# A deeper prefetch ring for the early modulation-weight units, with its semaphores, its counts and the place of the factor-row transfers

A Trainium2 kernel in raw Bass, reviewed for correctness before it was run.

## The reference

~~~python
import math
import jax, jax.numpy as jnp
from jax import lax
import numpy as np
D_MODEL = 1024
BATCH = 1
SEQ = 128
DEPTH = 2
DEC_BATCH = 1
DEC_SEQ = 512
PAST_LEN = 128
GRID_W = 64
CHUNK = 128
N_MIXERS = 2
N_A = (DEPTH + 1) // 2
N_B = DEPTH // 2
A_HEADS = 4
A_DV = D_MODEL // A_HEADS
A_DK = A_DV // 2
A_IN = 2 * A_HEADS * A_DK + 2 * A_HEADS * A_DV + 4 * A_HEADS
A_FBIAS_LO = 3.0
A_FBIAS_HI = 6.0
B_HEADS = 8
B_DK = D_MODEL // B_HEADS
B_DV = 2 * D_MODEL // B_HEADS
B_IN = 2 * B_HEADS * B_DK + 2 * B_HEADS * B_DV
B_DECAY_BASE = 5.0
ROPE_BASE = 10000.0
D_FF = ((8 * D_MODEL // 3 + 127) // 128) * 128
CONV_W = 3
EPS = 1e-6
kernel_name = 'hybrid_mlstm_retention_diffusion_step'
F32 = jnp.float32
def rmsnorm(x, g):
    xf = x.astype(F32)
    y = xf * lax.rsqrt(jnp.mean(xf * xf, axis=-1, keepdims=True) + EPS)
    return (y * g.astype(F32)).astype(x.dtype)
def head_norm(h, g):
    mu = jnp.mean(h, axis=-1, keepdims=True)
    var = jnp.mean(jnp.square(h - mu), axis=-1, keepdims=True)
    return (h - mu) * lax.rsqrt(var + EPS) * g.astype(F32)
def modulation(cond, w, b):
    mod = jax.nn.silu(cond) @ w + b
    return [m[:, None, :] for m in jnp.split(mod, 6, axis=-1)]
def flip_t(a):
    return jnp.flip(a, axis=2)
def to_chunks(a):
    nc = a.shape[2] // CHUNK
    a = a.reshape(a.shape[:2] + (nc, CHUNK) + a.shape[3:])
    return jnp.moveaxis(a, 2, 0)
def from_chunks(a):
    a = jnp.moveaxis(a, 0, 2)
    return a.reshape(a.shape[:2] + (a.shape[2] * a.shape[3],) + a.shape[4:])
def mlstm_scan(q, k, v, ig, lf, C0, n0, m0):
    causal = jnp.tril(jnp.ones((CHUNK, CHUNK), bool))
    def step(carry, xs):
        C, n, m = carry
        qj, kj, vj, ij, fj = xs
        a = jnp.cumsum(fj, axis=-1)
        g = a[..., -1]
        dmat = jnp.where(causal, a[..., :, None] - a[..., None, :] + ij[..., None, :], -jnp.inf)
        inter = m[..., None] + a
        m_q = jnp.maximum(inter, jnp.max(dmat, axis=-1))
        w_intra = jnp.exp(dmat - m_q[..., None])
        w_inter = jnp.exp(inter - m_q)
        s = jnp.einsum('bhld,bhsd->bhls', qj, kj) * w_intra
        num = jnp.einsum('bhls,bhsv->bhlv', s, vj) + w_inter[..., None] * jnp.einsum('bhld,bhdv->bhlv', qj, C)
        den = jnp.sum(s, axis=-1) + w_inter * jnp.einsum('bhld,bhd->bhl', qj, n)
        h = num / jnp.maximum(jnp.abs(den), jnp.exp(-m_q))[..., None]
        w_s = g[..., None] - a + ij
        m_new = jnp.maximum(m + g, jnp.max(w_s, axis=-1))
        ws = jnp.exp(w_s - m_new[..., None])
        dec = jnp.exp(m + g - m_new)
        kw = kj * ws[..., None]
        C_new = dec[..., None, None] * C + jnp.einsum('bhsd,bhsv->bhdv', kw, vj)
        n_new = dec[..., None] * n + jnp.sum(kw, axis=2)
        return (C_new, n_new, m_new), h
    xs = (to_chunks(q), to_chunks(k), to_chunks(v), to_chunks(ig), to_chunks(lf))
    (C, n, m), hs = lax.scan(step, (C0, n0, m0), xs)
    return from_chunks(hs), C, n, m
def mlstm_mixer(u, w_in, b_gate, g_norm, w_out, C0, n0, m0):
    B, T, _ = u.shape
    z = jnp.einsum('btd,de->bte', u, w_in).astype(F32)
    hk, hv = A_HEADS * A_DK, A_HEADS * A_DV
    q, k, v, o, gates = jnp.split(z, [hk, 2 * hk, 2 * hk + hv, 2 * hk + 2 * hv], axis=-1)
    q = q.reshape(B, T, A_HEADS, A_DK).transpose(0, 2, 1, 3)
    k = (k * (A_DK ** -0.5)).reshape(B, T, A_HEADS, A_DK).transpose(0, 2, 1, 3)
    v = v.reshape(B, T, A_HEADS, A_DV).transpose(0, 2, 1, 3)
    gates = (gates.reshape(B, T, 4, A_HEADS) + b_gate.astype(F32)).transpose(2, 0, 3, 1)
    ig_f, lf_f = gates[0], jax.nn.log_sigmoid(gates[1])
    ig_b, lf_b = gates[2], jax.nn.log_sigmoid(gates[3])
    C0, n0, m0 = C0.astype(F32), n0.astype(F32), m0.astype(F32)
    h_f, Cf, nf, mf = mlstm_scan(q, k, v, ig_f, lf_f, C0[:, 0], n0[:, 0], m0[:, 0])
    h_b, Cb, nb, mb = mlstm_scan(flip_t(q), flip_t(k), flip_t(v), flip_t(ig_b), flip_t(lf_b),
                                 C0[:, 1], n0[:, 1], m0[:, 1])
    h = head_norm((h_f + flip_t(h_b)).transpose(0, 2, 1, 3), g_norm)
    h = h.reshape(B, T, hv) * jax.nn.sigmoid(o)
    y = h.astype(u.dtype) @ w_out
    return y, jnp.stack([Cf, Cb], 1), jnp.stack([nf, nb], 1), jnp.stack([mf, mb], 1)
def axial_rope(x, rows, cols):
    half = x.shape[-1] // 2
    quarter = half // 2
    inv = ROPE_BASE ** (-jnp.arange(quarter, dtype=F32) / quarter)
    def rot(xp, pos):
        ang = pos.astype(F32)[:, None] * inv
        cos, sin = jnp.cos(ang)[:, None, :], jnp.sin(ang)[:, None, :]
        x1, x2 = xp[..., :quarter], xp[..., quarter:]
        return jnp.concatenate([x1 * cos - x2 * sin, x1 * sin + x2 * cos], axis=-1)
    return jnp.concatenate([rot(x[..., :half], rows), rot(x[..., half:], cols)], axis=-1)
def retention_scan(q, k, v, log_gamma, S0):
    idx = jnp.arange(CHUNK, dtype=F32)
    lg = log_gamma[:, None]
    tri = jnp.tril(jnp.ones((CHUNK, CHUNK), bool))
    diff = jnp.where(tri, idx[:, None] - idx[None, :], 0.0)
    decay_mat = jnp.where(tri, jnp.exp(diff[None] * lg[..., None]), 0.0)
    xi = jnp.exp((idx + 1.0) * lg)
    zeta = jnp.exp((CHUNK - 1.0 - idx) * lg)
    chunk_decay = jnp.exp(CHUNK * log_gamma)
    def step(S, xs):
        qj, kj, vj = xs
        s = jnp.einsum('bhld,bhsd->bhls', qj, kj) * decay_mat
        o = jnp.einsum('bhls,bhsv->bhlv', s, vj) + xi[..., None] * jnp.einsum('bhld,bhdv->bhlv', qj, S)
        S_new = chunk_decay[:, None, None] * S + jnp.einsum('bhsd,bhsv->bhdv', kj * zeta[..., None], vj)
        return S_new, o
    S, hs = lax.scan(step, S0, (to_chunks(q), to_chunks(k), to_chunks(v)))
    return from_chunks(hs), S
def retention_mixer(u, w_in, decay_exp, g_norm, w_out, S0, grid):
    B, T, _ = u.shape
    z = jnp.einsum('btd,de->bte', u, w_in).astype(F32)
    hk, hv = B_HEADS * B_DK, B_HEADS * B_DV
    q, k, v, gate = jnp.split(z, [hk, 2 * hk, 2 * hk + hv], axis=-1)
    q = q.reshape(B, T, B_HEADS, B_DK)
    k = (k * (B_DK ** -0.5)).reshape(B, T, B_HEADS, B_DK)
    if grid is not None:
        q = axial_rope(q, grid[0], grid[1])
        k = axial_rope(k, grid[0], grid[1])
    q, k = q.transpose(0, 2, 1, 3), k.transpose(0, 2, 1, 3)
    v = v.reshape(B, T, B_HEADS, B_DV).transpose(0, 2, 1, 3)
    log_gamma = jnp.log1p(-jnp.exp2(-decay_exp.astype(F32)))
    S0 = S0.astype(F32)
    h_f, S_f = retention_scan(q, k, v, log_gamma[0], S0[:, 0])
    h_b, S_b = retention_scan(flip_t(q), flip_t(k), flip_t(v), log_gamma[1], S0[:, 1])
    h = head_norm((h_f + flip_t(h_b)).transpose(0, 2, 1, 3), g_norm).reshape(B, T, hv)
    h = h * jax.nn.silu(gate)
    return h.astype(u.dtype) @ w_out, jnp.stack([S_f, S_b], 1)
def dwconv3(h, w, b):
    L = h.shape[-2]
    hp = jnp.pad(h, [(0, 0)] * (h.ndim - 2) + [(1, 1), (0, 0)])
    return hp[..., 0:L, :] * w[0] + hp[..., 1:L + 1, :] * w[1] + hp[..., 2:L + 2, :] * w[2] + b
def conv_ffn(u, w_up, conv_w, conv_b, w_down, grid):
    B, T, _ = u.shape
    h = u @ w_up
    if grid is None:
        h = dwconv3(h, conv_w, conv_b)
    else:
        n_rows = grid[2]
        h = dwconv3(h.reshape(B, n_rows, GRID_W, 2 * D_FF), conv_w, conv_b).reshape(B, T, 2 * D_FF)
    g, up = jnp.split(h, 2, axis=-1)
    return (jax.nn.gelu(g, approximate=True) * up) @ w_down
def trunk(x, cond, grid, st_C, st_n, st_m, st_S, norm_gain, ada_w, ada_b,
          ml_w_in, ml_b_gate, ml_norm, ml_w_out, ret_w_in, ret_decay, ret_norm, ret_w_out,
          ffn_w_up, ffn_conv, ffn_conv_b, ffn_w_down):
    Cs, ns, ms, Ss = [], [], [], []
    for i in range(DEPTH):
        sh1, sc1, g1, sh2, sc2, g2 = modulation(cond, ada_w[i], ada_b[i])
        u = rmsnorm(x, norm_gain[i, 0]) * (1 + sc1) + sh1
        j = i // N_MIXERS
        if i % N_MIXERS == 0:
            y, C, n, m = mlstm_mixer(u, ml_w_in[j], ml_b_gate[j], ml_norm[j], ml_w_out[j],
                                     st_C[:, j], st_n[:, j], st_m[:, j])
            Cs.append(C)
            ns.append(n)
            ms.append(m)
        else:
            y, S = retention_mixer(u, ret_w_in[j], ret_decay[j], ret_norm[j], ret_w_out[j], st_S[:, j], grid)
            Ss.append(S)
        x = x + g1 * rmsnorm(y, norm_gain[i, 1])
        u = rmsnorm(x, norm_gain[i, 2]) * (1 + sc2) + sh2
        f = conv_ffn(u, ffn_w_up[i], ffn_conv[i], ffn_conv_b[i], ffn_w_down[i], grid)
        x = x + g2 * rmsnorm(f, norm_gain[i, 3])
    return x, Cs, ns, ms, Ss
def setup_inputs(seed: int = 0) -> dict:
    key = jax.random.key(seed)
    ks = jax.random.split(key, 32)
    nrm = lambda k, shape, s: jax.random.normal(k, shape, F32) * s
    f_bias = jnp.linspace(A_FBIAS_LO, A_FBIAS_HI, A_HEADS, dtype=F32)
    b_gate = nrm(ks[10], (N_A, 4, A_HEADS), 0.1)
    b_gate = b_gate.at[:, 1].add(f_bias).at[:, 3].add(f_bias)
    decay = B_DECAY_BASE + jnp.arange(B_HEADS, dtype=F32) + nrm(ks[14], (N_B, 2, B_HEADS), 0.1)
    return {
        'x_prompt': nrm(ks[0], (BATCH, SEQ, D_MODEL), 1.0),
        'x_sample': nrm(ks[1], (DEC_BATCH, DEC_SEQ, D_MODEL), 1.0),
        'state_mlstm_C': nrm(ks[2], (DEC_BATCH, N_A, 2, A_HEADS, A_DK, A_DV), 0.5),
        'state_mlstm_n': nrm(ks[3], (DEC_BATCH, N_A, 2, A_HEADS, A_DK), 0.5),
        'state_mlstm_m': nrm(ks[4], (DEC_BATCH, N_A, 2, A_HEADS), 1.0),
        'state_ret_S': nrm(ks[5], (DEC_BATCH, N_B, 2, B_HEADS, B_DK, B_DV), 1.0),
        'c': nrm(ks[6], (DEC_BATCH, D_MODEL), 1.0),
        'c_ctx': nrm(ks[7], (D_MODEL,), 1.0),
        'norm_gain': 1.0 + nrm(ks[8], (DEPTH, 4, D_MODEL), 0.02),
        'ada_w': nrm(ks[9], (DEPTH, D_MODEL, 6 * D_MODEL), 0.5 * D_MODEL ** -0.5),
        'ada_b': nrm(ks[11], (DEPTH, 6 * D_MODEL), 0.1),
        'ml_w_in': nrm(ks[12], (N_A, D_MODEL, A_IN), D_MODEL ** -0.5),
        'ml_b_gate': b_gate,
        'ml_norm': 1.0 + nrm(ks[13], (N_A, A_HEADS, A_DV), 0.02),
        'ml_w_out': nrm(ks[15], (N_A, A_HEADS * A_DV, D_MODEL), (A_HEADS * A_DV) ** -0.5),
        'ret_w_in': nrm(ks[16], (N_B, D_MODEL, B_IN), D_MODEL ** -0.5),
        'ret_decay': decay,
        'ret_norm': 1.0 + nrm(ks[17], (N_B, B_HEADS, B_DV), 0.02),
        'ret_w_out': nrm(ks[18], (N_B, B_HEADS * B_DV, D_MODEL), (B_HEADS * B_DV) ** -0.5),
        'ffn_w_up': nrm(ks[19], (DEPTH, D_MODEL, 2 * D_FF), D_MODEL ** -0.5),
        'ffn_conv': nrm(ks[20], (DEPTH, CONV_W, 2 * D_FF), 0.5),
        'ffn_conv_b': nrm(ks[21], (DEPTH, 2 * D_FF), 0.02),
        'ffn_w_down': nrm(ks[22], (DEPTH, D_FF, D_MODEL), D_FF ** -0.5),
    }
def reference(x_prompt, x_sample, state_mlstm_C, state_mlstm_n, state_mlstm_m, state_ret_S, c, c_ctx,
              norm_gain, ada_w, ada_b, ml_w_in, ml_b_gate, ml_norm, ml_w_out,
              ret_w_in, ret_decay, ret_norm, ret_w_out, ffn_w_up, ffn_conv, ffn_conv_b, ffn_w_down):
    weights = (norm_gain, ada_w, ada_b, ml_w_in, ml_b_gate, ml_norm, ml_w_out,
               ret_w_in, ret_decay, ret_norm, ret_w_out, ffn_w_up, ffn_conv, ffn_conv_b, ffn_w_down)
    Bp = x_prompt.shape[0]
    z_C = jnp.zeros((Bp, N_A, 2, A_HEADS, A_DK, A_DV), F32)
    z_n = jnp.zeros((Bp, N_A, 2, A_HEADS, A_DK), F32)
    z_m = jnp.zeros((Bp, N_A, 2, A_HEADS), F32)
    z_S = jnp.zeros((Bp, N_B, 2, B_HEADS, B_DK, B_DV), F32)
    y_prompt, Cs, ns, ms, Ss = trunk(x_prompt, c_ctx[None, :], None, z_C, z_n, z_m, z_S, *weights)
    ROWS = x_sample.shape[1] // GRID_W
    t = jnp.arange(ROWS * GRID_W)
    grid = (t // GRID_W, t % GRID_W, ROWS)
    y_sample, _, _, _, _ = trunk(x_sample, c, grid, state_mlstm_C, state_mlstm_n, state_mlstm_m,
                                 state_ret_S, *weights)
    dt = x_prompt.dtype
    new_mlstm_C = jnp.stack(Cs, 1).astype(dt)
    new_mlstm_n = jnp.stack(ns, 1).astype(dt)
    new_mlstm_m = jnp.stack(ms, 1).astype(dt)
    new_ret_S = jnp.stack(Ss, 1).astype(dt)
    return (y_prompt, y_sample, new_mlstm_C, new_mlstm_n, new_mlstm_m, new_ret_S)
_drawn_inputs = setup_inputs
def setup_inputs(seed=0):
    import zlib
    import numpy as np
    out = dict(_drawn_inputs(seed))
    spreads = {}
    factors = {'ml_norm': 7.803, 'ret_norm': 8.0, 'ffn_conv_b': 4.188}
    for name, (base, spread) in spreads.items():
        noise = np.random.default_rng([zlib.crc32(name.encode()), seed]).standard_normal(out[name].shape)
        drawn = base * np.exp(spread * noise) if base else spread * noise
        out[name] = __import__('jax').numpy.asarray(drawn.astype(out[name].dtype))
    for name, factor in factors.items():
        out[name] = (out[name] * factor).astype(out[name].dtype)
    return out
~~~

## The kernel before

This version passed the check below.

Parts that the change does not touch are left out, as marked.

~~~python
from contextlib import ExitStack, contextmanager
import math
import numpy as np
import concourse.bass as bass
from concourse import mybir
F32 = mybir.dt.float32
F32R = mybir.dt.float32r
ACT = mybir.ActivationFunctionType
ALU = mybir.AluOpType
ds = bass.ds
P = 128
D_MODEL = 1024
KT = D_MODEL // P
PROMPT = 128
SAMPLE = 512
TOK = PROMPT + SAMPLE
HALF = TOK // 2
CH = TOK // P
GRID_W = 64
WIDE = 512
DEPTH = 2
D_FF = 2816
FT = D_FF // P
HALVES = (FT // 2 - 1, FT // 2 + 1)
A_HEADS, B_HEADS = 4, 8
DK, DV = 128, 256
EPS = 1e-6
SLOTS = 4
UNIT = 2048
MASKED = -1e30
COL_GAIN = 0
COL_CCTX = 64
COL_C = 72
COL_MLN = 80
COL_RETN = 88
COL_ADAB = 128
COL_CONV = 256
COL_CONVB = 256 + DEPTH * 3 * 2 * FT
COLS = 5 * P
# ... lines 40 to 48 left out
@contextmanager
def loop(eng, turns, **per_turn):
    starts = {}
    with eng.Fori(0, turns) as i:
        for name, (tally, per) in per_turn.items():
            starts[name] = tally.n
            tally.turn, tally.per = i, per
        yield i
    for name, (tally, per) in per_turn.items():
        assert tally.n - starts[name] == per, (name, tally.n - starts[name], per)
        tally.n = starts[name] + per * turns
        tally.turn = None
def hybrid_step(nc, x_prompt, x_sample, st_C, st_n, st_m, st_S, c_lat, c_ctx, norm_gain, ada_w, ada_b,
# ... lines 62 to 64 left out
    with ExitStack() as ctx:
        def sb(name, shape, stack=ctx, dt=F32):
            return stack.enter_context(nc.sbuf_tensor(name, shape, dt))
        def sem(name):
            return ctx.enter_context(nc.semaphore(name))
# ... lines 70 to 77 left out
        sq = sb("sq", [P, 2, TOK])
        sqsum = sb("sqsum", [P, TOK])
        tok_rstd = sb("tok_rstd", [P, CH])
        diag = sb("diag", [P, CH, P])
        ada_mem = sb("ada_mem", [P, SLOTS, 256])
        ada_rows = ada_mem[:, 0:2, :].rearrange("p s m -> p (s m)")
# ... lines 84 to 89 left out
        x_sum = tok_rstd
        row_mem = sb("row_mem", [P, 3, D_MODEL])
        ident, mean_w, ones, add_rows = (common[:, 0:P], common[:, P:2 * P], common[:, 2 * P:3 * P],
                                         common[:, 3 * P:3 * P + 2])
# ... lines 94 to 96 left out
        u_high, u_low = h_both[:, 0:KT, :], h_both[:, KT:2 * KT, :]
        w_high_both = sb("w_high", [P, 2, UNIT], dt=F32R)
        w_high = [w_high_both[:, s, :] for s in range(2)]
        ring, ring_low = [], []
        mixer = ExitStack()
        for pair, stack in (((0, 1), ctx), ((2, 3), mixer)):
            with ExitStack() as place:
                ring += [sb(f"ring{s}", [P, UNIT], place) for s in pair]
            low_both = sb(f"ring_low{pair[0]}", [P, 2, UNIT], stack, F32R)
            ring_low += [low_both[:, s, :] for s in range(2)]
        def mb(name, shape):
# ... lines 108 to 111 left out
        hT_low = sb("hT_low", [P, 2 * B_HEADS, TOK], mixer, F32R)
        h_units = hT[:, :, :].rearrange("p a t -> p (a t)").rearrange("p (n m) -> p n m", m=UNIT)
        h_units_high = hT_low[:, :, :].rearrange("p a t -> p (a t)").rearrange("p (n m) -> p n m", m=UNIT)
        xflat = xT[:, :, :].rearrange("p k t -> p (k t)")
        y_tok = xflat.rearrange("p (c m) -> p c m", m=D_MODEL)
        x_tok = uT[:, :, :].rearrange("p k t -> p (k t)").rearrange("p (c m) -> p c m", m=D_MODEL)
        vt_n, kz_n, qz_n = CH * 2 * (DV + 1), CH * DK, (CH - 1) * P
        vt = xflat[:, 0:vt_n].rearrange("p (c h v) -> p c h v", c=CH, h=2)
        kzf, kzb = (xflat[:, vt_n + d * kz_n:vt_n + (d + 1) * kz_n].rearrange("p (c k) -> p c k", k=DK) for d in range(2))
        qz_at = vt_n + 2 * kz_n
        qzf, qzb = (xflat[:, qz_at + d * qz_n:qz_at + (d + 1) * qz_n].rearrange("p (c l) -> p c l", l=P) for d in range(2))
        hn = sq[:, :, :].rearrange("p a t -> p (a t)").rearrange("p (c v) -> p c v", v=DV)
        stats = mb("stats", [P, CH, 6])
# ... lines 125 to 134 left out
        W = hT[:, 14:16, :].rearrange("p d (c l) -> p d c l", l=P)
# ... lines 136 to 150 left out
        Dm = ada_mem[:, :, :].rearrange("p s m -> p (s m)").rearrange("p (h l) -> p h l", l=P)
        Pm = diag
        Sout = sqsum[:, 0:2 * DV].rearrange("p (d v) -> p d v", d=2)
        zcol = sb("zcol", [P, 2, B_HEADS], ret_mem)
        cdcol = sb("cdcol", [P, 2, B_HEADS], ret_mem)
        XI = sb("XI", [P, 2, B_HEADS, P], ret_mem)
# ... lines 157 to 162 left out
        for s in range(2):
            with ExitStack() as place:
                turn.append(sb(f"turn{s}", [P, UNIT], place))
            turn_low.append(sb(f"turn_low{s}", [P, UNIT], turn_mem, F32R))
        turn_mem.close()
        mixer.close()
        start_mem = (turn[0], turn[1], ring[1], ring[2], ring[3])
        START_AT = (0, 1, 2, 3, 4, 0, 1, 3)
        scale_bias = pre_a[:, 1, :, 0]
        ffn_mem = ExitStack()
        w_low = [sb(f"w_low{s}", [P, UNIT], ffn_mem, F32R) for s in range(2)]
        act_high = sb("act_high", [P, max(HALVES), TOK], ffn_mem, F32R)
        act_low = sb("act_low", [P, max(HALVES), TOK], ffn_mem, F32R)
        conv = sq
        square_dump = (sq[:, 0, 0:512], sq[:, 1, 0:512])
        post_rows = ((sqsum[:, 0:512], diag[:, 0:4, :].rearrange("p c l -> p (c l)")),
                     (row_mem[:, 0, 0:512], row_mem[:, 0, 512:1024]))
        pre_rows = (row_mem[:, 1, :], row_mem[:, 2, :])
        gap_places = (y_tok[:, 0:4, WIDE:2 * WIDE], y_tok[:, 0:4, 0:WIDE])
        lead_high_ml = [act[:, 4:8, :].rearrange("p a t -> p (a t)")[:, 0:UNIT] for act in (act_high, act_low)]
        lead_high_ret = [hT_low[:, k:k + 4, :].rearrange("p a t -> p (a t)")[:, 0:UNIT] for k in (0, 4)]
        end_scaled = [ring[c // 4][:, c % 4 * 512:(c % 4 + 1) * 512] for c in range(CH)]
        ffn_mem.close()
        io_mem = ExitStack()
        for s in range(2, SLOTS):
            sb(f"ring_hole{s}", [P, UNIT], io_mem)
        rows = sb("rows", [P, 5, P], io_mem)
        xin = sb("xin", [P, CH, D_MODEL], io_mem)
        io_mem.close()
        krt = hT[:, 0, :]
        early_at = hT[:, 0:8, :].rearrange("p a t -> p (a t)")
        early_end = hT[:, 14:16, :].rearrange("p a t -> p (a t)")
        early = ((early_at[:, 0:UNIT],), (early_at[:, UNIT:2 * UNIT],),
                 (early_at[:, 2 * UNIT:2 * UNIT + UNIT // 2], early_end[:, 0:UNIT // 2]),
                 (xflat[:, vt_n:vt_n + UNIT],))
        EARLY = len(early)
        PJ = ctx.enter_context(nc.psum_tensor("PJ", [P, 2, 2, 512], F32))
        AT = ctx.enter_context(nc.psum_tensor("AT", [P, 4, 512], F32))
        ATf = AT[:, :, :].rearrange("p b n -> p (b n)")
        def chunks(bank):
            return ATf[:, bank * 512:bank * 512 + TOK].rearrange("p (c l) -> p c l", l=P)
        rstd = ATf[:, 1024:1024 + TOK]
        SPARE_BANKS = (PJ[:, 0, 1, :], PJ[:, 1, 0, :], PJ[:, 1, 1, :])
        FFN_BANKS = (AT[:, 0, :], AT[:, 1, :], AT[:, 2, :], AT[:, 3, :], PJ[:, 0, 0, :])
        END_BANKS = (AT[:, 0, :], AT[:, 2, :], PJ[:, 1, 0, :], PJ[:, 0, 1, :], PJ[:, 1, 1, :])
        PART_BANKS = ((FFN_BANKS, SPARE_BANKS[1:] + (AT[:, 0, :], AT[:, 1, :], AT[:, 2, :])), (FFN_BANKS, END_BANKS))
        FIRST_BANKS = ((PJ[:, 0, 0, :], PJ[:, 0, 1, :], PJ[:, 1, 0, :], PJ[:, 1, 1, :], AT[:, 3, :]),
                       (PJ[:, 0, 0, :],) + END_BANKS[1:])
        OUT_BANKS = ((PJ[:, 0, 0, :], PJ[:, 0, 1, :], PJ[:, 1, 0, :], PJ[:, 1, 1, :], AT[:, 3, :]), END_BANKS)
        TURN_BANKS = (AT[:, 1, :], AT[:, 3, :])
        ADA_BANKS = ((AT[:, 1, :], AT[:, 0, :]),) * 3 + ((AT[:, 0, :],) * 2, (PJ[:, 0, 1, :],) * 2, (AT[:, 1, :], AT[:, 0, :]))
        ring_full = [sem(f"ring_full{s}") for s in range(SLOTS)]
        made = [sem(f"made{s}") for s in range(SLOTS)]
        turned = sem("turned")
        pj_free = [sem("pj_free0"), sem("pj_free1")]
        const_in, rows_in, rows_zero, silu_zero = sem("const_in"), sem("rows_in"), sem("rows_zero"), sem("silu_zero")
        x_in, x_squared = [sem(f"x_in{c}") for c in range(CH)], sem("x_squared")
        start_full, start_made = [sem(f"start_full{n}") for n in range(5)], sem("start_made")
        start_row, start_turned, start_mod = sem("start_row"), sem("start_turned"), sem("start_mod")
        sums_zero = sem("sums_zero")
        early_full, early_made = [sem("early_full0"), sem("early_full1")], [sem("early_made0"), sem("early_made1")]
        early_more = [sem("early_more0"), sem("early_more1")]
        gates_in, mlc_in = sem("gates_in"), sem("mlc_in")
        h_split, l_split = [sem("h_split0"), sem("h_split1")], [sem("l_split0"), sem("l_split1")]
        uh_ready, ul_ready, acth_ready, ada_row = sem("uh_ready"), sem("ul_ready"), sem("acth_ready"), sem("ada_row")
        prod_ready, ada_done, mod_ready = sem("prod_ready"), sem("ada_done"), sem("mod_ready")
        diag_ready, rstd_full = sem("diag_ready"), sem("rstd_full")
        out_by_vector = sem("out_by_vector")
        silu_ready, out_by_scalar = sem("silu_ready"), sem("out_by_scalar")
        std_ready = sem("std_ready")
        lead_taps, led_out = sem("lead_taps"), sem("led_out")
        hth_ready, htl_ready = sem("hth_ready"), sem("htl_ready")
        scaled_ready, u_ready = sem("scaled_ready"), sem("u_ready")
        conv_begun, gelu_ready, act_ready = sem("conv_begun"), sem("gelu_ready"), sem("act_ready")
        rope_ready, swap_in = sem("rope_ready"), sem("swap_in")
        score_full, p_ready, kz_ready, qz_ready = sem("score_full"), sem("p_ready"), sem("kz_ready"), sem("qz_ready")
        state_in, ds_full, st_ready, state_out = sem("state_in"), sem("ds_full"), sem("st_ready"), sem("state_out")
        ret_state_in = sem("ret_state_in")
        o_full, o_free, var_ready, hstd_ready = sem("o_full"), sem("o_free"), sem("var_ready"), sem("hstd_ready")
        hn_ready, ht_full, h_ready = sem("hn_ready"), sem("ht_full"), sem("h_ready")
        ml_in, ml_zero, rowf_ready, rowe_ready, rowb_ready = (sem("ml_in"), sem("ml_zero"), sem("rowf_ready"),
                                                              sem("rowe_ready"), sem("rowb_ready"))
        rowT_full, bc_full, arg_ready, exp_ready, bcol_ready = (sem("rowT_full"), sem("bc_full"), sem("arg_ready"),
                                                                sem("exp_ready"), sem("bcol_ready"))
        ret_in, ret_arg, ret_exp = sem("ret_in"), sem("ret_arg"), sem("ret_exp")
        out_staged, out_done, m_out = sem("out_staged"), sem("out_done"), sem("m_out")
        x_saved, x_back = sem("x_saved"), sem("x_back")
        run_done, bank_read = sem("run_done"), sem("bank_read")
        out0_full = [sem("out0_full0"), sem("out0_full1")]
        factor_ready, row_out, row_in = sem("factor_ready"), sem("row_out"), sem("row_in")
        y_squared, y_std, t_ready, end_out = sem("y_squared"), sem("y_std"), sem("t_ready"), sem("end_out")
        x_new, x_std, xs_ready, xs_turned = sem("x_new"), sem("x_std"), sem("xs_ready"), sem("xs_turned")
        uh_tok, ul_tok = sem("uh_tok"), sem("ul_tok")
        dve_own, act_own = sem("dve_own"), sem("act_own")
        GROUPS = [A_HEADS // 2, B_HEADS // 2]
        HK = [A_HEADS * DK, B_HEADS * DK]
        HV = [A_HEADS * DV, B_HEADS * DV]
        w_in = [ml_w_in, ret_w_in]
        w_out = [ml_w_out, ret_w_out]
        OUT0_HIGH = (h_units_high[:, 4, :], h_units_high[:, 3, :])
        OUT0_ORDER = (4, 5, 6, 7, 0, 1, 2, 3)
        EVACS_BEFORE_ML = 3
        EVACS_BEFORE_RET = EVACS_BEFORE_ML + 7 * GROUPS[0] + FT - 2
        PARTS = [(0, 0), (0, 16), (0, 32), (1, 0), (1, 16), (1, 32)]
        P_START, P_EARLY, P_OUT, P_GAP, P_TURN = 0, (1, 2), 3, 4, 5
        GAP_N = 2 * KT + KT
        GAP_AT = {0: (0, 1), 3: (2, 3), 6: (4, 5), 9: (6, 7)}
        OUT_STEPS = {0: 1, 2: 2, 3: 3, 5: 4, 6: 5, 8: 6, 9: 7}
        OUT1_SLOT = (2, 3, 0, 1, 2, 3)
        OUT1_UNITS = 8
        TURN_N = GAP_N + KT
        OUT1_N = TURN_N + KT - len(OUT1_SLOT)
        GROUP = ((0, PROMPT), (PROMPT, TOK))
        def late_full(n):
            return n // 2 + 1 - KT // 2
        FFN = (("up", HALVES[0] // 2, 0), ("down", KT // 2, 0), ("up", HALVES[1] // 2, HALVES[0]),
               ("down", KT // 2, HALVES[0]))
        LAST_UNITS = (((0, 0, 4), (0, 4, 4), (0, 8, 2), (1, 0, 4), (1, 4, 4), (1, 8, 2)),
                      ((0, 0, 4), (0, 4, 4), (0, 8, 4), (1, 4, 4), (1, 0, 4), (1, 8, 4)))
        LAST_RUNS = ((0, 0), (0, 1), (1, 0), (1, 1), (0, 2), (1, 2), (0, 3), (1, 3), (0, 4), (1, 4))
        TURN_BEHIND = {(0, 3): 0, (0, 4): 1, (1, 4): 2}
        END_STEPS = (("y", 0), ("x", 0), ("y", 1), ("s", 0), ("x", 1), ("y", 2), ("s", 1), ("u", 0), ("x", 2), ("y", 3),
                     ("s", 2), ("u", 1), ("x", 3), ("y", 4), ("s", 3), ("u", 2), ("x", 4), ("s", 4), ("u", 3), ("u", 4))
        NEXT = ((0, 24), (1, 0), (1, 24))
        RUNS_AT = (0, 15, 70, 105, 160)
        READ_AT = (0, 10, 30, 40)
        ROWS_IN = (96, 192, 288, 352)
        PART_RUNS = CH * len(LAST_UNITS[0])
        LEAD = 2 * P
        block = ctx.enter_context(nc.Block())
        @block.sync
        def _(sp):
            uses = [Tally() for _ in range(SLOTS)]
            def load(slot, src, k, width, outputs):
                if uses[slot].turn is not None or uses[slot].n > 0:
                    sp.wait_ge(made[slot], uses[slot].now())
                dst = ring[slot][:, 0:k * width].rearrange("p (k m) -> p k m", k=k)
                sp.dma_start(dst, src.rearrange("(k p) m -> p k m", p=P)).then_inc(ring_full[slot], 16)
                uses[slot].add(outputs)
            def per(*outputs):
                return {f"s{s}": (uses[s], n) for s, n in enumerate(outputs)}
            splits = [Tally(), Tally()]
            def load_ffn(slot, n, first, up):
                dst = ring[slot][:, :].rearrange("p (b k m) -> p b k m", k=KT, b=2)
                for b in range(2):
                    sp.dma_start(dst[:, b, :, :], up[:, ds(n * P + (first * P + b * D_FF), P)].rearrange(
                        "(k p) m -> p k m", p=P)).then_inc(ring_full[slot], 16)
            def ada_unit(part, k):
                layer, first = PARTS[part]
                return ada_w[layer, k * P:(k + 1) * P, first * P:first * P + UNIT]
            def load_ada(part, k, slot):
                if uses[slot].n > 0:
                    sp.wait_ge(made[slot], uses[slot].now())
                sp.dma_start(ring[slot][:, :], ada_unit(part, k)).then_inc(ring_full[slot], 16)
                uses[slot].add()
            def load_early(n):
                if n >= EARLY:
                    sp.wait_ge(early_made[n % 2], (n - EARLY) // 2 + 1)
                rows_of, places = ada_unit(P_EARLY[n // KT], n % KT), early[n % EARLY]
                wide = UNIT // len(places)
                for i, place in enumerate(places):
                    sp.dma_start(place, rows_of[:, i * wide:(i + 1) * wide]
                                 ).then_inc(early_full[n % EARLY] if n % EARLY < 2 else early_more[n % 2], 16)
            def load_late(n, part, k):
                sp.wait_ge(early_made[n % 2], n // 2)
                sp.dma_start(h_units[:, n % 2, :], ada_unit(part, k)).then_inc(early_full[n % 2], 16)
            def load_gap(k):
                n = GAP_N + k
                if k < 2:
                    sp.wait_ge(xs_turned, 2 * CH)
                sp.wait_ge(early_made[n % 2], n // 2)
                sp.dma_start(gap_places[n % 2], ada_unit(P_GAP, k).rearrange("p (c m) -> p c m", m=WIDE)
                             ).then_inc(early_full[n % 2], 16)
            def load_turn(k):
                n = TURN_N + k
                sp.wait_ge(early_made[n % 2], n // 2)
                sp.dma_start(turn[n % 2][:, :], ada_unit(P_TURN, k)).then_inc(early_full[n % 2], 16)
            def load_out1(u):
                nh, k0 = u // 4, u % 4 * 4
                src = w_out[1][0, k0 * P:(k0 + 4) * P, nh * WIDE:(nh + 1) * WIDE]
                if u < len(OUT1_SLOT):
                    if u >= 4:
                        sp.wait_ge(run_done, RUNS_AT[2] + CH * (u - 3))
                    load(OUT1_SLOT[u], src, 4, WIDE, 0)
                else:
                    n = OUT1_N + u
                    sp.wait_ge(early_made[n % 2], n // 2)
                    sp.dma_start(turn[n % 2][:, :].rearrange("p (k m) -> p k m", m=WIDE),
                                 src.rearrange("(k p) m -> p k m", p=P)).then_inc(early_full[n % 2], 16)
            sp.wait_ge(rows_zero, 1)
            sp.dma_start(rows[0:96, 1, :], ada_b.rearrange("l (t m) -> (l t) m", m=P)).then_inc(rows_in, 16)
# ... lines 354 to 374 left out
            for layer in range(DEPTH):
# ... lines 376 to 468 left out
                up, down = ffn_w_up[layer], ffn_w_down[layer]
                for kind, turns, first in FFN:
                    start = kind == "up" and first == 0
                    if kind == "down":
# ... lines 473 to 486 left out
                        continue
                    with loop(sp, turns - start, sp0=(splits[0], 1), sp1=(splits[1], 1)) as i:
                        for s in range(2):
                            sp.wait_ge(l_split[s], splits[s].add())
# ... lines 491 to 504 left out
        def _(pool):
# ... lines 506 to 537 left out
            for layer in range(DEPTH):
                if layer == 0:
# ... lines 540 to 563 left out
                    pool.wait_ge(turned, CH + 1)
                    pool.wait_ge(x_squared, CH)
                    pool.dma_start(mlc[:, :], k_ml).then_inc(mlc_in, 16)
                    pool.wait_ge(scaled_ready, KT)
                    pool.memset(vt[:, :, :, DV:DV + 1], 1.0).then_inc(ml_zero, 1)
                    def ml_head(h):
                        hd.add()
                        if h > 0:
                            pool.wait_ge(hn_ready, hd.now(1))
                        for d in range(2):
                            pool.dma_start(Cst[:, d, 0, 0:DV], st_C[0, 0, d, h]).then_inc(state_in, 16)
                            with nc.allow_non_contiguous_dma(reason="normaliser state, one number a partition"):
                                pool.dma_start(Cst[:, d, 0, DV:DV + 1],
                                               st_n[0, 0, d, h, :].unsqueeze(1)).then_inc(state_in, 16)
                        pool.wait_ge(exp_ready, h + 1)
                        for d in range(2):
                            pool.tensor_tensor(qz[d][:, :, :].rearrange("p c l -> p (c l)"), qk[:, h % 2, PROMPT:TOK],
                                               winter[:, d, :, :].rearrange("p c l -> p (c l)"),
                                               ALU.mult).then_inc(qz_ready, 1)
                    pool.wait_ge(rowb_ready, 2)
                    with nc.allow_non_contiguous_dma(reason="one number a partition"):
                        for d in range(2):
                            pool.dma_start(new_m[0, 0, d, :].unsqueeze(1), m0col[32 * d:32 * d + A_HEADS, :]
                                           ).then_inc(m_out, 16)
                    for h in range(A_HEADS):
                        ml_head(h)
                        if h == 0:
                            pool.wait_ge(factor_ready, 3)
                            write_rows(0, 0, post_a[:, 0, :, :])
                            write_rows(0, 1, pre_a[:, 1, :, :])
                            write_rows(1, 0, post_a[:, 1, :, :])
                        if h == 1:
                            pool.wait_ge(row_out, 96)
                            read_post(0)
                            read_pre(0)
                else:
                    pool.wait_ge(run_done, RUNS_AT[2])
                    pool.dma_start(krt, k_ret[:, 0:TOK]).then_inc(ret_in, 16)
                    pool.dma_start(rope[:, :], k_ret[:, TOK:TOK + 2 * SAMPLE]).then_inc(ret_in, 16)
                    pool.wait_ge(xs_turned, 4 * CH)
                    pool.memset(vt[:, :, :, DV:DV + 1], 1.0).then_inc(ml_zero, 1)
                    pool.wait_ge(ret_exp, 3)
                    ropn = Tally()
                    with loop(pool, GROUPS[1], ropn=(ropn, 1), hd=(hd, 2)) as g:
                        pool.wait_ge(rope_ready, ropn.add())
                        for hh in range(2):
                            pool.wait_ge(hn_ready, hd.add() - 1)
                            for d in range(2):
                                pool.tensor_tensor(
                                    qz[d][:, :, :], qk[:, hh, PROMPT:TOK].rearrange("p (c l) -> p c l", l=P),
                                    XI[:, d, ds(g * 2 + hh, 1), :].to_broadcast([P, CH - 1, P]),
                                    ALU.mult).then_inc(qz_ready, 1)
                if layer == 0:
                    pool.wait_ge(bank_read, READ_AT[1])
                    read_post(1)
                    pool.wait_ge(factor_ready, 4)
                    write_rows(1, 1, pre_a[:, 0, :, :])
                    pool.wait_ge(row_out, 128)
# ... lines 622 to 651 left out
        def _(a):
# ... lines 653 to 697 left out
            def high_h(k, heads):
                a.wait_ge(h_ready, heads)
                a.activation(h_both[:, k, :], hT[:, k, :], ACT.Copy).then_inc(hth_ready, 1)
            def high_weights(s, wide=UNIT, back=0):
                a.wait_ge(ring_full[s], landed[s].add(2) * 16)
                a.wait_ge(made[s], outs[s].now(back))
                a.activation(w_high[s][:, 0:wide], ring[s][:, 0:wide], ACT.Copy).then_inc(h_split[s], 1)
            def high_out1(u):
                if u < len(OUT1_SLOT):
                    slot = OUT1_SLOT[u]
                    src = ring[slot]
                    a.wait_ge(ring_full[slot], landed[slot].add() * 16)
                else:
                    src = turn[u % 2]
                    a.wait_ge(early_full[u % 2], 16 * late_full(OUT1_N + u))
                a.wait_ge(run_done, RUNS_AT[2] + CH * (u - 1))
                a.activation(w_high[u % 2][:, :], src[:, :], ACT.Copy).then_inc(h_split[u % 2], 1)
# ... lines 715 to 798 left out
            for layer in range(DEPTH):
# ... lines 800 to 978 left out
                else:
# ... lines 980 to 994 left out
                    a.activation(x_sums[:, 2:3], eps[:, 0:1], ACT.Gelu_apprx_tanh)
                def up_pair(t, tile, s_in, led=False, early=False, wide=UNIT):
                    def convolve(b, src):
                        scale = cols[:, ds(t + (COL_CONV + (layer * 3 + 1) * 2 * FT + b * FT), 1)]
# ... lines 999 to 1041 left out
                def last_down(part):
                    gap = 2 * layer + 1
                    runs = RUNS_AT[gap] + PART_RUNS * part
                    units = LAST_UNITS[part]
                    for n in range(len(units)):
                        if part == 0 and layer == 0 and n == 2:
                            ada_row_out(P_GAP)
                        if part == 0 or n + 2 < len(units):
                            a.wait_ge(run_done, runs + CH * (n + 1))
                            high_weights(n % 2, units[n + 2][2] * WIDE if n + 2 < len(units) else UNIT)
                        if part == 1 and n == 2:
                            for c in range(CH):
# ... lines 1054 to 1056 left out
                    if part == 1:
                        if layer == 0:
                            high_lead(0, lead_high_ml[0], 1)
                        for n, (kind, c) in enumerate(END_STEPS):
                            if gap < 3 or kind == "y":
                                end_step(gap, kind, c, None)
                            if layer == 0 and n == 2:
                                high_lead(1, lead_high_ml[1], 1)
                for kind, turns, first in FFN:
                    out_per = 2 if kind == "up" else 1
                    tallies = dict(pjn=(pjn, 2 * out_per), f0=(free[0], out_per), f1=(free[1], out_per),
                                   o0=(outs[0], out_per), o1=(outs[1], out_per), l0=(landed[0], 2), l1=(landed[1], 2))
                    if kind == "up":
# ... lines 1070 to 1073 left out
                        narrow = int(first > 0)
                        with loop(a, turns - led - narrow, **tallies, act=(actn, 2), prod=(prodn, 2)) as i:
                            for j in range(2):
                                up_pair(i * 2 + (first + 2 * led + j), i * 2 + (2 * led + j), j)
                        if narrow:
                            for j in range(2):
                                tile = 2 * (turns - 1) + j
                                up_pair(first + tile, tile, j)
                    else:
                        last_down(int(first > 0))
        @block.vector
        def _(v):
# ... lines 1086 to 1102 left out
            def first_rstd():
                v.wait_ge(std_ready, 1)
                link(v.reciprocal(tok_rstd[:, :], tok_rstd[:, :]))
                v.tensor_tensor(diag[:, :, :], ident.unsqueeze(1).to_broadcast([P, CH, P]),
                                tok_rstd[:, :].unsqueeze(2).to_broadcast([P, CH, P]), ALU.mult).then_inc(diag_ready, 1)
                v.wait_ge(rstd_full, 1)
# ... lines 1109 to 1159 left out
            highs = [Tally(), Tally()]
            def low_weights(s, wide=UNIT):
                v.wait_ge(h_split[s], highs[s].add())
                v.tensor_tensor(w_low[s][:, 0:wide], ring[s][:, 0:wide], w_high[s][:, 0:wide].bitcast(F32), ALU.subtract
                                ).then_inc(l_split[s], 1)
            def low_out1(u):
                src, low = ((ring[OUT1_SLOT[u]], ring_low[OUT1_SLOT[u]]) if u < len(OUT1_SLOT) else
                            (turn[u % 2], turn_low[u % 2]))
                v.wait_ge(h_split[u % 2], highs[u % 2].add())
# ... lines 1169 to 1216 left out
            for layer in range(DEPTH):
# ... lines 1218 to 1279 left out
                def ret_tables():
                    B = B_HEADS
# ... lines 1282 to 1515 left out
                def taps(t, b, led=False, early=False):
# ... lines 1517 to 1536 left out
                    return (done, 2 * layer + b + 1) if led else (done, free[s].add())
                def up_pair(t, tile, slot, led=False, early=False, wide=UNIT):
                    taps(t, 0, led, early)
                    if early:
# ... lines 1541 to 1550 left out
                def last_down(part):
# ... lines 1552 to 1554 left out
                    for n, (nh, k0, nk) in enumerate(units):
# ... lines 1556 to 1564 left out
                        if part == 1 and n == 2:
                            for c in range(CH):
                                v.wait_ge(run_done, runs + CH * n + c + 1)
                                y = y_tok[:, c, 0:WIDE]
                                v.tensor_tensor(y, PART_BANKS[1][0][c], y, ALU.add).then_inc(bank_read, 1)
                        if part == 0 or n + 2 < len(units):
                            low_weights(n % 2, units[n + 2][2] * WIDE if n + 2 < len(units) else UNIT)
                    if part == 1:
                        if layer == 0:
# ... lines 1574 to 1582 left out
                v.wait_ge(state_out, 64 * A_HEADS + layer * 32 * B_HEADS)
                for kind, turns, first in FFN:
                    if kind == "up":
                        for s in range(2):
                            outs[s].add(2 * turns)
                        led = int(first == 0)
                        if led:
                            up_pair(0, 0, 0, early=True)
                            up_pair(1, 1, 1, True)
                        narrow = int(first > 0)
                        with loop(v, turns - led - narrow, own=(own, 4), pjn=(pjn, 4), cv=(cvn, 4), ge=(gen, 2),
                                  f0=(free[0], 2), f1=(free[1], 2), h0=(highs[0], 1), h1=(highs[1], 1)) as i:
                            for j in range(2):
                                up_pair(i * 2 + (first + 2 * led + j), i * 2 + (2 * led + j), j)
                        if narrow:
                            for j in range(2):
                                tile = 2 * (turns - 1) + j
                                up_pair(first + tile, tile, j)
                    else:
                        last_down(int(first > 0))
        @block.tensor
        def _(pe):
# ... lines 1605 to 1619 left out
            def first_rstd():
                pe.wait_ge(diag_ready, 1)
                d = diag[:, :, :].rearrange("p c t -> p (c t)")
                pe.matmul(rstd[:, 0:512], ones, d[:, 0:512], start=True, stop=True)
                pe.matmul(rstd[:, 512:TOK], ones, d[:, 512:TOK], start=True, stop=True).then_inc(rstd_full, 1)
# ... lines 1625 to 1636 left out
                for odd in range(2):
                    for j in range(4):
                        k = 2 * j + odd
                        w = 32 if k == 0 else 2
                        ins = pe.matmul(AT[32 * j:32 * j + w, c % 2, 0:2 * P], silu(k), rows_at[:, k, :, :],
                                        start=(odd == 0), stop=(odd == 1))
                ins.then_inc(start_made, 1)
            def start_turn(c):
                if c < KT - 1:
                    pe.wait_ge(start_row, c + 1)
                else:
                    pe.wait_ge(ada_row, 1)
                for b in range(2):
                    at = 2 * P + 4 * c + 2 * b
                    ins = pe.matmul(AT[:, c % 2, at:at + 2], ada_mem[:, c % 4, b * P:(b + 1) * P], add_rows, start=True, stop=True)
                ins.then_inc(start_turned if c < KT - 1 else ada_done, 1)
            def ada_out(part, j, k):
                return ADA_BANKS[part][0][32 * j:32 * j + (32 if k == 0 else 2), :]
            def early_step(n, part, k):
                if k == 0:
                    pe.wait_ge(ada_row, part)
                if n < 2 * KT:
                    places, turns = early[n % EARLY], n // EARLY + 1
                    if n % EARLY < 2:
                        pe.wait_ge(early_full[n % EARLY], 16 * turns)
                    else:
                        pe.wait_ge(early_more[n % 2], 16 * len(places) * turns)
                else:
                    places = ((h_units[:, n % 2, :],) if n < GAP_N else
                              [gap_places[n % 2][:, j, :] for j in range(4)] if n < TURN_N else (turn[n % 2],))
                    pe.wait_ge(early_full[n % 2], 16 * late_full(n))
                wide = UNIT // len(places)
                for j in range(4):
                    rows_at = places[j * 512 // wide]
                    at = j * 512 % wide
                    ins = pe.matmul(ada_out(part, j, k), silu(k), rows_at[:, at:at + 512],
                                    start=(k == 0), stop=(k == KT - 1))
                ins.then_inc(early_made[n % 2], 1)
            def ada_turn(part):
                pe.wait_ge(ada_row, part + 1)
                pe.wait_ge(mod_ready, part)
                for t in range(4):
                    ins = pe.transpose(ADA_BANKS[part][1][:, t * P:(t + 1) * P], ada_rows[:, t * P:(t + 1) * P], ident)
                ins.then_inc(ada_done, 1)
            def project_split(weights_high, weights_low, kts, at, step, high, low, s, source_ready=None):
                for k in range(kts):
                    if source_ready:
                        split, before = source_ready
                        pe.wait_ge(split, before + k + 1)
                    for n, (w, x) in enumerate(((weights_high, high), (weights_high, low), (weights_low, high))):
                        for b in range(2):
                            ins = pe.matmul(PJ[:, s, b, 0:HALF], w[:, at + k * step:at + k * step + P],
                                            x[:, k, b * HALF:(b + 1) * HALF],
# ... lines 1690 to 1785 left out
            for layer in range(DEPTH):
# ... lines 1787 to 1887 left out
                def out_run(u, c):
                    low = ring_low[OUT1_SLOT[u]] if u < len(OUT1_SLOT) else turn_low[u % 2]
                    return chunk_run(w_high[u % 2], low, h_both, hT_low, u % 4 * 4, 4, c, OUT_BANKS[u // 4][c],
                                     u % 4 == 0, u % 4 == 3)
# ... lines 1892 to 2101 left out
                def last_down(part):
# ... lines 2103 to 2130 left out
                    last_runs(2 * layer + 1, run)
                for kind, turns, first in FFN:
                    out_per = 2 if kind == "up" else 1
                    def ffn_unit(j):
# ... lines 2135 to 2141 left out
                    begun = int(first == 0)
                    with loop(pe, turns - begun, pjn=(pjn, 2 * out_per), f0=(free[0], out_per), f1=(free[1], out_per),
                              sp0=(splits[0], 1), sp1=(splits[1], 1)):
                        for j in range(2):
                            ffn_unit(j)
                for s in range(2):
                    full[s].add(FT + 2 * len(LAST_UNITS[0]))
_INS = ['x_prompt', 'x_sample', 'state_mlstm_C', 'state_mlstm_n', 'state_mlstm_m', 'state_ret_S', 'c', 'c_ctx',
        'norm_gain', 'ada_w', 'ada_b', 'ml_w_in', 'ml_b_gate', 'ml_norm', 'ml_w_out', 'ret_w_in', 'ret_decay',
        'ret_norm', 'ret_w_out', 'ffn_w_up', 'ffn_conv', 'ffn_conv_b', 'ffn_w_down']
_OUTS = [(1, PROMPT, D_MODEL), (1, SAMPLE, D_MODEL), (1, 1, 2, A_HEADS, DK, DV), (1, 1, 2, A_HEADS, DK),
# ... lines 2153 to 2182 left out
def kernel(**inputs):
# ... lines 2184 to 2188 left out
    for name, a in {**given, **{"k_" + n: a for n, a in shape_constants().items()}}.items():
        arrays[f"in_{name}"] = a
        args.append(nc.dram_tensor(f"in_{name}", a.shape, mybir.dt.from_np(a.dtype), kind="ExternalInput").ap())
    for i, shape in enumerate(_OUTS):
        args.append(nc.dram_tensor(f"out_{i}", shape, F32, kind="ExternalOutput").ap())
    args.append(nc.dram_tensor("x_saved_dram", (P, KT, TOK), F32, kind="Internal").ap())
    args.append(nc.dram_tensor("rows_dram", (4, 2, 2, D_MODEL), F32, kind="Internal").ap())
    hybrid_step(nc, *args)
    r = run_bass_kernel_spmd(nc, [arrays], core_ids=[0])
    return tuple(r.results[0][f"out_{i}"] for i in range(len(_OUTS)))
~~~

## The change

The sixteen early units of `ada_w` (parts 1 and 2 of layer 0) stream through a ring of places that lie idle during the first projections. The change widens that ring from four places to six by borrowing `row_mem`, `sqsum` and `diag`, which, apart from `diag` in `first_rstd`, hold nothing until the gap rows are read back. Each new place gets its own landing semaphore, and `late_full` is restated for any ring depth. The factor-row writes and the read-back into the borrowed memory move one mLSTM head later on the Pool queue.

~~~diff
--- before.py
+++ after.py
@@ -193,9 +193,12 @@
         early_at = hT[:, 0:8, :].rearrange("p a t -> p (a t)")
         early_end = hT[:, 14:16, :].rearrange("p a t -> p (a t)")
         early = ((early_at[:, 0:UNIT],), (early_at[:, UNIT:2 * UNIT],),
                  (early_at[:, 2 * UNIT:2 * UNIT + UNIT // 2], early_end[:, 0:UNIT // 2]),
-                 (xflat[:, vt_n:vt_n + UNIT],))
+                 (xflat[:, vt_n:vt_n + UNIT],),
+                 (row_mem[:, 0:2, :].rearrange("p s m -> p (s m)"),),
+                 (row_mem[:, 2, 0:UNIT // 4], row_mem[:, 2, UNIT // 4:UNIT // 2], sqsum[:, 0:UNIT // 4],
+                  diag[:, 0:4, :].rearrange("p c l -> p (c l)")))
         EARLY = len(early)
         PJ = ctx.enter_context(nc.psum_tensor("PJ", [P, 2, 2, 512], F32))
         AT = ctx.enter_context(nc.psum_tensor("AT", [P, 4, 512], F32))
         ATf = AT[:, :, :].rearrange("p b n -> p (b n)")
@@ -220,9 +223,9 @@
         start_full, start_made = [sem(f"start_full{n}") for n in range(5)], sem("start_made")
         start_row, start_turned, start_mod = sem("start_row"), sem("start_turned"), sem("start_mod")
         sums_zero = sem("sums_zero")
         early_full, early_made = [sem("early_full0"), sem("early_full1")], [sem("early_made0"), sem("early_made1")]
-        early_more = [sem("early_more0"), sem("early_more1")]
+        early_more = [sem("early_more0"), sem("early_more1"), sem("early_more2"), sem("early_more3")]
         gates_in, mlc_in = sem("gates_in"), sem("mlc_in")
         h_split, l_split = [sem("h_split0"), sem("h_split1")], [sem("l_split0"), sem("l_split1")]
         uh_ready, ul_ready, acth_ready, ada_row = sem("uh_ready"), sem("ul_ready"), sem("acth_ready"), sem("ada_row")
         prod_ready, ada_done, mod_ready = sem("prod_ready"), sem("ada_done"), sem("mod_ready")
@@ -273,9 +276,9 @@
         TURN_N = GAP_N + KT
         OUT1_N = TURN_N + KT - len(OUT1_SLOT)
         GROUP = ((0, PROMPT), (PROMPT, TOK))
         def late_full(n):
-            return n // 2 + 1 - KT // 2
+            return n // 2 + 1 - KT + (2 * KT - 1 - n % 2) // EARLY + 1
         FFN = (("up", HALVES[0] // 2, 0), ("down", KT // 2, 0), ("up", HALVES[1] // 2, HALVES[0]),
                ("down", KT // 2, HALVES[0]))
         LAST_UNITS = (((0, 0, 4), (0, 4, 4), (0, 8, 2), (1, 0, 4), (1, 4, 4), (1, 8, 2)),
                       ((0, 0, 4), (0, 4, 4), (0, 8, 4), (1, 4, 4), (1, 0, 4), (1, 8, 4)))
@@ -321,9 +324,9 @@
                 rows_of, places = ada_unit(P_EARLY[n // KT], n % KT), early[n % EARLY]
                 wide = UNIT // len(places)
                 for i, place in enumerate(places):
                     sp.dma_start(place, rows_of[:, i * wide:(i + 1) * wide]
-                                 ).then_inc(early_full[n % EARLY] if n % EARLY < 2 else early_more[n % 2], 16)
+                                 ).then_inc(early_full[n % EARLY] if n % EARLY < 2 else early_more[n % EARLY - 2], 16)
             def load_late(n, part, k):
                 sp.wait_ge(early_made[n % 2], n // 2)
                 sp.dma_start(h_units[:, n % 2, :], ada_unit(part, k)).then_inc(early_full[n % 2], 16)
             def load_gap(k):
@@ -586,14 +589,14 @@
                             pool.dma_start(new_m[0, 0, d, :].unsqueeze(1), m0col[32 * d:32 * d + A_HEADS, :]
                                            ).then_inc(m_out, 16)
                     for h in range(A_HEADS):
                         ml_head(h)
-                        if h == 0:
+                        if h == 1:
                             pool.wait_ge(factor_ready, 3)
                             write_rows(0, 0, post_a[:, 0, :, :])
                             write_rows(0, 1, pre_a[:, 1, :, :])
                             write_rows(1, 0, post_a[:, 1, :, :])
-                        if h == 1:
+                        if h == 2:
                             pool.wait_ge(row_out, 96)
                             read_post(0)
                             read_pre(0)
                 else:
@@ -1659,9 +1662,9 @@
                     places, turns = early[n % EARLY], n // EARLY + 1
                     if n % EARLY < 2:
                         pe.wait_ge(early_full[n % EARLY], 16 * turns)
                     else:
-                        pe.wait_ge(early_more[n % 2], 16 * len(places) * turns)
+                        pe.wait_ge(early_more[n % EARLY - 2], 16 * len(places) * turns)
                 else:
                     places = ((h_units[:, n % 2, :],) if n < GAP_N else
                               [gap_places[n % 2][:, j, :] for j in range(4)] if n < TURN_N else (turn[n % 2],))
                     pe.wait_ge(early_full[n % 2], 16 * late_full(n))
~~~

## The check

The check is the build for the chip, then a run in the instruction-level simulator with its race detector on. The run must end, and the outputs must be finite and agree with the reference within bounds. The ways it can end:

A. it passes
B. a data race: two accesses to the same memory (SBUF, PSUM or DRAM) that nothing orders, a PSUM bank conflict among them
C. a semaphore race: a wait that different increments can meet, or an increment or clear that is not ordered with a wait and can change what the wait sees
D. deadlock or hang: instructions wait on each other for ever, whether the build finds the cycle, the simulator stops, or the run times out
E. NaN or inf turns up in an output or on the way
F. wrong values: finite, but they differ from the reference by more than the check allows
G. a read of memory that was never written or still holds another tile's data, or an access out of bounds
H. the build refuses the kernel: no space, an operand or instruction that the hardware rules do not allow, or a check of the builder such as low-precision accumulation
I. the chip stops the program with an error

## The review, before the run

**Shapes of the new places.** Place 4 is `row_mem[:, 0:2, :]` flattened, 2 × 1024 = 2048 = `UNIT` columns. Place 5 is four pieces of 512: two halves of `row_mem[:, 2]`, `sqsum[:, 0:512]` and `diag[:, 0:4, :]` flattened. In `load_early`, `wide` is 2048 and then 512. In `early_step`, `places[j * 512 // wide]` picks piece j at offset 0 for place 5, and piece 0 at 512·j for place 4. The two sides agree.

**Landing semaphores.** Places 0 and 1 use `early_full`, and places 2 to 5 use `early_more[n % EARLY - 2]`, indices 0 to 3, on both engines. The Trainium skill's DMA page gives 16 per finished DMA. Place 5 issues four DMAs per turn, and PE waits for `16 * len(places) * turns`, which is 64 and then 128. Place 2 waits for 32, 64 and 96 on n = 2, 8, 14. Each wait is for the full total. The next turn's DMAs are issued only after PE has consumed the previous turn, so later increments cannot satisfy an earlier wait.

**Reuse inside the ring.** `sp.wait_ge(early_made[n % 2], (n - EARLY) // 2 + 1)` still works because 6 is even, so n and n − 6 share a parity. For n = 6 the wait is `early_made[0]` ≥ 1 (unit 0 read). For n = 15 it is `early_made[1]` ≥ 5 (unit 9 read).

**`late_full`.** `early_full[0]` now receives n = 0, 6, 12 and `early_full[1]` receives 1, 7, 13, three each. The formula gives (15 − p)//6 + 1 = 3 for both parities. At n = 16 it yields 8 + 1 − 8 + 3 = 4, which is three early landings plus one late. At n = 40 (`OUT1_N + 6`) it yields 16, three early plus the thirteenth late landing of that parity. Putting 4 in place of `EARLY` gives back the old expression.

**Places shared with the mixer.** Units 12 to 15 were the last users of places 0 to 3 before, and 12 % 6 to 15 % 6 are again 0 to 3. Every later write to `hT`, `W`, `kzf` or `qzf` therefore meets the same last early reader. Places 4 and 5 end sooner, at n = 10 and n = 11.

**Borrowed memory against the row read-back.** `read_post(0)` and `read_pre(0)` should refill exactly these bytes, judging by `post_rows` and `pre_rows`. Pool first waits for `factor_ready` 3 and then `row_out` 96. The third factor needs part 2's modulation, which follows PE's step 15 through `ada_row`, `ada_turn` and `ada_done`. PE's earlier reads are therefore ordered ahead of the refill.

**Moving the rows one head later.** Pool used to wait for `factor_ready` 3 before `ml_head(1)`; it now waits before `ml_head(2)`. The condition did not need head 1 before, so it cannot stall now. The rows are needed no earlier than gap 0, after head 3, under the unchanged `ROWS_IN` totals. `row_out` still reaches 96 and then 128.

**mLSTM use of the same memory.** The old version refilled `sqsum`, `diag` and `row_mem` after head 1 while heads 2 and 3 still ran, and it passed. The per-head code therefore does not use these bytes. `Pm` and `Sout` sit beside `ret_mem` tensors and appear to serve retention only.

**Least trusted place.** This is the first fill of places 4 and 5, because `load_early(4)` and `load_early(5)` now wait for nothing themselves. `diag` is read by PE in `first_rstd`. Place 3 lies in `xflat`, so its fill must already follow the scaling of x, which follows `rstd_full` and PE's read of `diag`. In-order issue on sync then covers units 4 and 5, provided the omitted calls keep index order. A call site written as `EARLY - 1`, or a gate temporary in `sqsum` or `row_mem` before head 0, would race. A hard-coded 0 to 3 followed by `range(EARLY, …)` would hang. Nothing shown points to any of these.

**Limits and numerics.** Two more semaphores bring the visible total to roughly 125 of the 256 on the core, of which some are reserved. No SBUF is added. The matmuls, their order and their PSUM banks are unchanged.

Chances: A 75%, B 11%, C 2%, D 6%, E 1%, F 3%, G 1%, H 1%, I 0%.

Forecast: A

## The result

The version passed the check. It also gave the right result on a Trainium2 chip.

## An earlier try

An earlier version of this change deadlocked:

~~~text
DeadlockException: Deadlock detected!
simulate(): machine quiescent with 21 timeline(s) still parked — deadlock:
  core 0 I-1216: parked on SemWait { wait: SyncWait { sync_type: semaphore, id: 203, ant_name: Some("run_done"), wait_mode: sem_ge_imm, wait_value: Some(11), wait_reg: None }, receive_overhead_ns: 4 }
  core 0 I-162: parked on SemWait { wait: SyncWait { sync_type: semaphore, id: 133, ant_name: Some("early_made0"), wait_mode: sem_ge_imm, wait_value: Some(9), wait_reg: None }, receive_overhead_ns: 0 }
  core 0 I-3291: parked on SemWait { wait: SyncWait { sync_type: semaphore, id: 203, ant_name: Some("run_done"), wait_mode: sem_ge_imm, wait_value: Some(11), wait_reg: None }, receive_overhead_ns: 11 }
  core 0 I-6959: parked on DeviceAcquire { device: Engine { engine: PE, component: WAIT_STAGE }, role: OTHER, parts: DeviceParts { mask: 65535, mode: 0 } }
  core 0 I-6959: parked on SemWait { wait: SyncWait { sync_type: semaphore, id: 131, ant_name: Some("early_full0"), wait_mode: sem_ge_imm, wait_value: Some(80), wait_reg: None }, receive_overhead_ns: 29 }
[cut]
~~~

From that version to this one:

~~~diff
--- before.py
+++ after.py
@@ -271,19 +271,19 @@
         GAP_N = 2 * KT + KT
         GAP_AT = {0: (0, 1), 3: (2, 3), 6: (4, 5), 9: (6, 7)}
         OUT_STEPS = {0: 1, 2: 2, 3: 3, 5: 4, 6: 5, 8: 6, 9: 7}
         OUT1_SLOT = (2, 3, 0, 1, 2, 3)
         OUT1_UNITS = 8
         TURN_N = GAP_N + KT
         OUT1_N = TURN_N + KT - len(OUT1_SLOT)
         GROUP = ((0, PROMPT), (PROMPT, TOK))
         def late_full(n):
-            return n // 2 + 1 - KT // 2
+            return n // 2 + 1 - KT + (2 * KT - 1 - n % 2) // EARLY + 1
         FFN = (("up", HALVES[0] // 2, 0), ("down", KT // 2, 0), ("up", HALVES[1] // 2, HALVES[0]),
                ("down", KT // 2, HALVES[0]))
         LAST_UNITS = (((0, 0, 4), (0, 4, 4), (0, 8, 2), (1, 0, 4), (1, 4, 4), (1, 8, 2)),
                       ((0, 0, 4), (0, 4, 4), (0, 8, 4), (1, 4, 4), (1, 0, 4), (1, 8, 4)))
         LAST_RUNS = ((0, 0), (0, 1), (1, 0), (1, 1), (0, 2), (1, 2), (0, 3), (1, 3), (0, 4), (1, 4))
         TURN_BEHIND = {(0, 3): 0, (0, 4): 1, (1, 4): 2}
         END_STEPS = (("y", 0), ("x", 0), ("y", 1), ("s", 0), ("x", 1), ("y", 2), ("s", 1), ("u", 0), ("x", 2), ("y", 3),
                      ("s", 2), ("u", 1), ("x", 3), ("y", 4), ("s", 3), ("u", 2), ("x", 4), ("s", 4), ("u", 3), ("u", 4))
         NEXT = ((0, 24), (1, 0), (1, 24))
~~~

## Which parts matter

Each of these was run through the same check:

- the change without its part at lines 224 to 224 (from `early_more = [sem("early_more0"), sem("early_more1")]`) of the kernel before: was refused by the build ("IndexError: list index out of range /   line 2199, in kernel: hybrid_step(nc, *args) /   line 296, in hybrid_step: @block.sync")
- the change without its part at lines 325 to 325 (from `).then_inc(early_full[n % EARLY] if n % EARLY < 2 else early_more[n % `) of the kernel before: failed with a semaphore race ("SemaphoreRace: PE (I-5527) waits for semaphore $135 early_more0 >= 32, which can be met by SP (I-88) (incremented it to 16), SP (I-89) (incremented it to 32) and also by SP (I-89) (incremented it to 32), SP (I-95) (incremented it to 48): on hardware the wait may pass after either.")
- the change without its part at lines 595 to 1663 (from `if h == 1:`) of the kernel before: failed with a data race ("RaceCondition: Single-core race (core 0) / READ(row_mem) without proper synchronization with prior op WRITE(row_mem) that updates early_more2 to 16, but this READ only waited on early_more2 >= 0. The prior op is SDMA packets on HWDGE queue of SP (qSPDynamicHW) engines 0,1,2,3,4,5,6,7,8,9,10,11,12,13,14,15 (#35 on engine 0). / Prior Instruction I-95 :  SP DMACopy out=[dt.float32@row_mem_set:[[3072, 128], [1, 2048]]] in=[dt.float32@in_ada_w_set+3147776:[[6144, 128], [1, 2048]]] queue=qSPDynamicHW mode=Copy oob_is_err=True cce_op=AluOpType.bypass single_pac")

## Why

**The count in `late_full`.** This is the riskiest place, and the earlier try decides it. With six places, `early_full[0]` takes the landings of early units 0, 6 and 12, and `early_full[1]` those of 1, 7 and 13. That makes three per parity where four places gave four.

The new line `return n // 2 + 1 - KT + (2 * KT - 1 - n % 2) // EARLY + 1` gives 8 + 1 − 8 + 3 = 4 at n = 16, so PE waits for 64. That is three early landings plus the late load of unit 16. At n = 18 it gives 5.

The earlier try kept `n // 2 + 1 - KT // 2`, which is 5 at n = 16, or 80. In code order, PE's step 16 waits for `early_full0` ≥ 80. Only 64 can arrive before the next load of that parity, unit 18. That load first waits for `early_made0` ≥ 9, and the ninth increment comes from PE's step 16. The log shows both halves: PE's I-6959 parked on `early_full0` ≥ 80, and a wait on `early_made0` ≥ 9. The waits on `run_done` are consistent with PE having stopped there.

**One landing semaphore per extra place.** SP increments and PE waits on the same `early_more[n % EARLY - 2]`. The left-out runs cover all three sides of this.

- With only two semaphores, the index runs off the list and the build fails.
- With SP still on `early_more[n % 2]`, unit 4's DMA (I-95, into `row_mem`) raises the semaphore that unit 2 uses. PE's wait for 32 can then be met with unit 4's increments standing in for some of unit 2's.
- With PE still on `early_more[n % 2]`, PE reads `row_mem` having "only waited on early_more2 >= 0". Unit 4's landing is not awaited at all.

**Several DMAs on one semaphore.** Place 5 is filled by four DMAs that share `early_more[3]`. PE waits for `16 * len(places) * turns`, 64 and then 128, so only the whole set meets each wait. The next turn's DMAs are issued only after PE has read the last one.

**Reuse inside the ring.** `sp.wait_ge(early_made[n % 2], (n - EARLY) // 2 + 1)` holds because EARLY is even: units n and n − 6 share a parity. For n = 6 it is `early_made[0]` ≥ 1, and for n = 15 it is `early_made[1]` ≥ 5. An odd depth would pair a unit with the wrong counter (not run).

**Borrowed memory.** Places 4 and 5 are last read at units 10 and 11. The read-back into `row_mem`, `sqsum` and `diag` stands behind `pool.wait_ge(factor_ready, 3)` and `pool.wait_ge(row_out, 96)`. The third factor appears to follow part 2's modulation, hence PE's step 15. The lines that make that chain are left out, but the race detector accepted the order.

**What is not settled.** The later place of the row transfers was not tested alone. The run without lines 595 to 1663 reverted both `if h == 2:` and PE's wait, and its race is explained by PE's wait. Whether the transfers could have stayed at heads 0 and 1 is not run. What orders the first fill of places 4 and 5, which has no wait inside `load_early`, lies in call sites not printed. The pass shows that an order exists, not which line gives it.

## On a chip

A simulator pass does not show the timing with which a chip's DMA engines finish. The Trainium skill's DMA page says a semaphore gathers increments from up to 16 engines that finish independently, so a wait for less than the full total does not show which bytes have landed, and a later DMA in flight on the same semaphore can fill even a full total early. The early-ring waits printed here avoid both. This version also gave the right result on a Trainium2 chip, which supports that for the run made.

## The review in hindsight

The forecast was right. The deciding step was the count "At n = 16 it yields 8 + 1 − 8 + 3 = 4, which is three early landings plus one late". It was checked against the actual landings of units 0, 6 and 12, and this is exactly the number the earlier try got wrong. Matching SP's and PE's `early_more` index was the second sound step; the runs with either side reverted both fail.

The least trust went to the first fill of places 4 and 5, which the pass cleared. The known failure of this change lay in `late_full`. The review noted that 4 in place of `EARLY` gives the old expression, but did not say that keeping the old expression at depth six would make PE and the loader wait for each other.

## What to carry to other kernels

When a ring's depth changes, recount every later wait on its semaphores, including those of code that reuses the semaphore after the ring has ended. Here a constant that silently assumed four places deadlocked at the first late unit. Check that the producer's and the consumer's index expressions are the same and that the semaphore list is long enough. When several DMAs share a semaphore, wait for their full total and check that no DMA outside that total, the same place's next turn included, can increment it before theirs have all landed.
